# A change to a kernel

A Trainium2 kernel in Tile. Each change is traced through the code before it is run; then its result is given, and at the end why.

## The inputs

From the reference program:

~~~python
D_MODEL = 1024
BATCH = 1
SEQ = 2048
DEPTH = 1
MIX_WIDTH = D_MODEL
SB_WIDTH = D_MODEL // 2
SB_HEADS = 8
SB_HEAD_DIM = SB_WIDTH // SB_HEADS
POOL_WIDTH = MIX_WIDTH - SB_WIDTH
POOL_WINDOWS = (2, 4, 8, 16)
POOL_GROUPS = len(POOL_WINDOWS)
POOL_GROUP_DIM = POOL_WIDTH // POOL_GROUPS
IN_WIDTH = 3 * SB_WIDTH + POOL_WIDTH
D_FF = -(-8 * D_MODEL // (3 * 256)) * 256
Q_BLOCK = 128
N_MOD = 6
EPS = 1e-6
kernel_name = "hybrid_stickbreak_pool_block"
_drawn_inputs = setup_inputs
def setup_inputs(seed: int = 0) -> dict:
    key = jax.random.key(seed)
    ks = jax.random.split(key, 16)
    f32 = jnp.float32
    def nrm(k, shape, fan_in):
        return jax.random.normal(k, shape, f32) * fan_in ** -0.5
    def gain(k):
        return 1.0 + 0.05 * jax.random.normal(k, (DEPTH, D_MODEL), f32)
    return {
        "x": jax.random.normal(ks[0], (BATCH, SEQ, D_MODEL), f32),
        "c": jax.random.normal(ks[1], (BATCH, D_MODEL), f32),
        "w_cond": nrm(ks[2], (DEPTH, D_MODEL, N_MOD * D_MODEL), D_MODEL),
        "b_cond": 0.01 * jax.random.normal(ks[3], (DEPTH, N_MOD * D_MODEL), f32),
        "g_mix_pre": gain(ks[4]),
        "g_mix_post": gain(ks[5]),
        "w_in": nrm(ks[6], (DEPTH, D_MODEL, IN_WIDTH), D_MODEL),
        "w_pool": nrm(ks[7], (DEPTH, POOL_GROUPS, POOL_GROUP_DIM, POOL_GROUP_DIM), POOL_GROUP_DIM),
        "pool_scale": 1.0 + 0.1 * jax.random.normal(ks[8], (DEPTH, POOL_WIDTH), f32),
        "w_out": nrm(ks[9], (DEPTH, MIX_WIDTH, D_MODEL), MIX_WIDTH),
        "g_ffn_pre": gain(ks[10]),
        "g_ffn_post": gain(ks[11]),
        "w_gate": nrm(ks[12], (DEPTH, D_MODEL, D_FF), D_MODEL),
        "w_up": nrm(ks[13], (DEPTH, D_MODEL, D_FF), D_MODEL),
        "w_down": nrm(ks[14], (DEPTH, D_FF, D_MODEL), D_FF),
    }
def setup_inputs(seed=0):
    import zlib
    import numpy as np
    out = dict(_drawn_inputs(seed))
    spreads = {}
    factors = {'b_cond': 3.724}
    for name, (base, spread) in spreads.items():
        noise = np.random.default_rng([zlib.crc32(name.encode()), seed]).standard_normal(out[name].shape)
        drawn = base * np.exp(spread * noise) if base else spread * noise
        out[name] = __import__('jax').numpy.asarray(drawn.astype(out[name].dtype))
    for name, factor in factors.items():
        out[name] = (out[name] * factor).astype(out[name].dtype)
    return out
~~~

## The kernel

This version passes the check below.

~~~python
from contextlib import ExitStack
import concourse.bass as bass
import concourse.tile as tile
from concourse import mybir
from concourse.masks import make_identity
from concourse._compat import with_exitstack
F32 = mybir.dt.float32
F32R = mybir.dt.float32r
AF = mybir.ActivationFunctionType
ALU = mybir.AluOpType
ET = mybir.EngineType
PSUM = bass.MemoryType.PSUM
DRAM = bass.MemoryType.DRAM
P = 128
S = 2048
D = 1024
KC = D // P
HEADS = 8
DH = 64
SBW = 512
NG = 4
DFF = 2816
NF = DFF // P
TB = 512
NTB = S // TB
NT = S // P
EPS = 1e-6
NEG = -1e30
YGAP = 3
CGAP = 1
T1 = 1
T1S = 4
WT = 4
LAG = 2
OFF = 7
ZB, WB = 3, 2
@with_exitstack
def block_kernel(ctx, tc, x, c, w_cond, b_cond, g_mix_pre, g_mix_post, w_in, w_pool,
                 pool_scale, w_out, g_ffn_pre, g_ffn_post, w_gate, w_up, w_down, out):
    nc = tc.nc
    WOS = 1
    xf = x[0]
    of = out[0]
    w_cond, w_in, w_out = w_cond[0], w_in[0], w_out[0]
    w_gate, w_up, w_down = w_gate[0], w_up[0], w_down[0]
    w_pool = w_pool[0]
    def raw(ap):
        return ap.bitcast(F32)
    def split(hi, lo, src, low=nc.vector):
        nc.scalar.copy(hi, src)
        low.tensor_tensor(lo, src, raw(hi), ALU.subtract)
    def rows(w):
        return w.rearrange("(kc p) n -> p kc n", p=P)
    def mm3(ps, terms, first=True, last=True):
        n = len(terms)
        for i, ((lh, ll), (rh, rl)) in enumerate(terms):
            nc.tensor.matmul(ps, lh, rh, start=first and i == 0, stop=False)
            nc.tensor.matmul(ps, lh, rl, start=False, stop=False)
            nc.tensor.matmul(ps, ll, rh, start=False, stop=last and i == n - 1)
    def open_pool(stack, name, bufs=1, side=None):
        kw = {"side": side} if side else {}
        return stack.enter_context(tc.tile_pool(name=name, bufs=bufs, reuse_waits="tile", **kw))
    dram = ctx.enter_context(tc.tile_pool(name="dram", bufs=1, space=DRAM))
    const = ctx.enter_context(tc.tile_pool(name="const", bufs=1))
    def dt(name, shape):
        return dram.tile(shape, F32, tag=name, name=name)
    qd = [[dt(f"qd{i}_{tb}", [2, P, TB]) for tb in range(NTB)] for i in range(4)]
    kd = [[dt(f"kd{i}_{tb}", [2, P, TB]) for tb in range(NTB)] for i in range(4)]
    vd = [dt(f"vd{i}", [TB, HEADS, P]) for i in range(NTB)]
    mtd = [dt(f"mtd{i}", [KC, P, TB]) for i in range(NTB)]
    x1d = [dt(f"x1d{i}", [P, D]) for i in range(NT)]
    h2d = [dt(f"h2d{i}", [P, KC, P]) for i in range(NT // 2)]
    f0d = [dt(f"f0d{i}", [P, TB]) for i in range(NT // 2)]
    gmd = dt("gmd", [P, D])
    gfd = dt("gfd", [P, D])
    ident = const.tile([P, P], F32, tag="ident", name="ident")
    make_identity(nc, ident)
    mhalf = const.tile([P, 1], F32, tag="mhalf", name="mhalf")
    nc.vector.memset(mhalf, -0.5)
    mods = {n: const.tile([P, KC], F32, tag=n, name=n) for n in ("am", "bm", "af", "bf")}
    def rstd_of(pool, ss, name):
        v = pool.tile([P, 1], F32, tag="rs_v", bufs=2, name=f"{name}_v")
        nc.vector.tensor_scalar(v, ss, 1.0 / D, EPS, ALU.mult, ALU.add)
        r = pool.tile([P, 1], F32, tag="rs_r", bufs=2, name=f"{name}_r")
        nc.gpsimd.tensor_tensor(r, v, mhalf, ALU.pow)
        return r
    def modulated_t(pool, new_ps, xs, a, b, name):
        for half in range(2):
            pt = new_ps(f"{name}_pt{half}")
            for j in range(4):
                kc = 4 * half + j
                nc.tensor.transpose(pt[:, j * P:(j + 1) * P], xs[:, kc * P:(kc + 1) * P], ident)
            h32 = pool.tile([P, 4, P], F32, tag="h32", bufs=4 if pool is tokp else 2, name=f"{name}_h{half}")
            for j in range(4):
                kc = 4 * half + j
                if half:
                    nc.scalar.activation(h32[:, j, :], pt[:, j * P:(j + 1) * P], AF.Identity,
                                         bias=b[:, kc:kc + 1], scale=a[:, kc:kc + 1])
                else:
                    nc.vector.tensor_scalar(h32[:, j, :], pt[:, j * P:(j + 1) * P],
                                            a[:, kc:kc + 1], b[:, kc:kc + 1], ALU.mult, ALU.add)
            yield slice(4 * half, 4 * half + 4), h32
    ph1 = ExitStack()
    order = ExitStack()
    order.enter_context(tc.manual_schedule(engines={ET.PE, ET.Activation, ET.DVE, ET.Pool}))
    psp = ph1.enter_context(tc.tile_pool(name="ps1", bufs=2, space=PSUM, reuse_waits="tile"))
    c1 = open_pool(ph1, "c1")
    wst = open_pool(ph1, "wst", bufs=2)
    up = open_pool(ph1, "up")
    def psum(tag, bufs, name):
        return psp.tile([P, TB], F32, tag=tag, bufs=bufs, name=name)
    turn = [0]
    def mm_ps(name, alone=False):
        turn[0] += 1
        return z_ps(name) if turn[0] % 2 and not alone else psum("mm", 1, name)
    z_ps = lambda name: psum("z", ZB, name)
    t_ps = lambda name: psum("wt", WB, name)
    av_ps = lambda name: psum("av", 2, name)
    ident_r = c1.tile([P, P], F32R, tag="ident_r", name="ident_r")
    nc.vector.tensor_copy(ident_r, ident)
    ones = c1.tile([P, P], F32, tag="ones", name="ones")
    nc.vector.memset(ones, 1.0)
    neg32 = c1.tile([P, P], F32, tag="neg32", name="neg32")
    nc.gpsimd.memset(neg32, 0.0)
    nc.gpsimd.affine_select(out=neg32, in_=neg32, compare_op=ALU.is_gt, fill=NEG, base=0,
                            pattern=[[-1, P]], channel_multiplier=1)
    neg_r = c1.tile([P, P], F32R, tag="neg_r", name="neg_r")
    nc.vector.tensor_copy(neg_r, neg32)
    rcnt = c1.tile([P, 16], F32, tag="rcnt", name="rcnt")
    for j in range(16):
        nc.gpsimd.memset(rcnt[:, j:j + 1], 1.0 / (j + 1))
    colv = c1.tile([P, 68], F32, tag="colv", name="colv")
    cs = c1.tile([P, KC], F32, tag="cs", name="cs")
    wp = [(c1.tile([P, P], F32R, tag=f"wph{g}", name=f"wph{g}"),
           c1.tile([P, P], F32R, tag=f"wpl{g}", name=f"wpl{g}")) for g in range(NG)]
    halo = [c1.tile([P, 16], F32, tag=f"halo{g}", name=f"halo{g}") for g in range(NG)]
    hts = ExitStack()
    ha = open_pool(hts, "ha", side="right")
    hb = open_pool(hts, "hb", side="right")
    pro = ExitStack()
    hc = open_pool(pro, "hc", side="right")
    tokp = open_pool(pro, "tok", bufs=2, side="right")
    condst = ExitStack()
    cond = open_pool(condst, "cond", bufs=2, side="right")
    ht = {}
    lows = []
    c_sb = cond.tile([P, KC], F32, tag="c", bufs=1, name="c_sb")
    nc.sync.dma_start(c_sb, c[0].rearrange("(p kc) -> p kc", p=P))
    vrows = cond.tile([P, P], F32, tag="vrows", bufs=1, name="vrows")
    nc.sync.dma_start(vrows[0:48, :], b_cond[0].rearrange("(r q) -> r q", q=P))
    nc.sync.dma_start(vrows[48:56, :], g_mix_pre[0].rearrange("(r q) -> r q", q=P))
    nc.sync.dma_start(vrows[56:64, :], g_ffn_pre[0].rearrange("(r q) -> r q", q=P))
    nc.sync.dma_start(vrows[64:68, :], pool_scale[0].rearrange("(r q) -> r q", q=P))
    nc.scalar.activation(cs, c_sb, AF.Sigmoid)
    nc.vector.tensor_tensor(cs, cs, c_sb, ALU.mult)
    tv = t_ps("tv")
    nc.tensor.transpose(tv[:, 0:68], vrows[0:68, :], ident[0:68, 0:68])
    nc.vector.tensor_copy(colv, tv[:, 0:68])
    wc_rows = w_cond.rearrange("(p kc) n -> p kc n", p=P)
    def cond_step(acc, part, kc):
        wc = cond.tile([P, D], F32, tag="wc", bufs=4, name=f"wc{part}_{kc}")
        nc.sync.dma_start(wc, wc_rows[:, kc, part * D:(part + 1) * D])
        if kc == 0:
            nc.vector.tensor_scalar_mul(acc, wc, cs[:, 0:1])
        elif part > 1 and kc % 2:
            nc.scalar.mul(wc, wc, cs[:, kc:kc + 1])
            nc.gpsimd.tensor_tensor(acc, acc, wc, ALU.add)
        else:
            nc.vector.scalar_tensor_tensor(acc, wc, cs[:, kc:kc + 1], acc, ALU.mult, ALU.add)
    def new_acc(part):
        return cond.tile([P, D], F32, tag="acc", bufs=2, name=f"acc{part}")
    def column_part(acc, part, dst):
        ps = t_ps(f"cp{part}")
        for kc in range(KC):
            nc.tensor.matmul(ps[:, kc:kc + 1], acc[:, kc * P:(kc + 1) * P], ones[:, 0:1],
                             start=True, stop=True)
        nc.vector.tensor_tensor(dst, ps[:, 0:KC], colv[:, part * KC:(part + 1) * KC], ALU.add)
    def scale_part(acc, part, dst, g0):
        column_part(acc, part, dst)
        nc.vector.scalar_tensor_tensor(dst, dst, 1.0, colv[:, g0:g0 + KC], ALU.add, ALU.mult)
    def gate_part(acc, part, g_post, dst):
        g = cond.tile([1, D], F32, tag="grow", bufs=1, name=f"gr{part}")
        nc.sync.dma_start(g, g_post)
        b = cond.tile([1, D], F32, tag="brow", bufs=1, name=f"br{part}")
        nc.sync.dma_start(b, b_cond[:, part * D:(part + 1) * D])
        o = cond.tile([P, D], F32, tag="wc", bufs=4, name=f"go{part}")
        for half in range(2):
            cols = slice(half * TB, (half + 1) * TB)
            ps = z_ps(f"gp{part}_{half}")
            nc.tensor.matmul(ps, ones, acc[:, cols], start=True, stop=False)
            nc.tensor.matmul(ps, ones[0:1, :], b[0:1, cols], start=False, stop=True)
            pg = z_ps(f"gg{part}_{half}")
            nc.tensor.matmul(pg, ones[0:1, :], g[0:1, cols], start=True, stop=True)
            nc.scalar.copy(o[:, cols], ps)
            nc.vector.tensor_tensor(o[:, cols], o[:, cols], pg, ALU.mult)
        nc.sync.dma_start(dst, o)
    def rest_of_cond():
        for part in (2, 3, 4, 5):
            acc = new_acc(part)
            for kc in range(KC):
                yield lambda: cond_step(acc, part, kc)
            for _ in range(CGAP):
                yield lambda: None
            if part == 2:
                yield lambda: gate_part(acc, part, g_mix_post, gmd)
            elif part == 3:
                yield lambda: column_part(acc, part, mods["bf"])
            elif part == 4:
                yield lambda: scale_part(acc, part, mods["af"], 56)
            else:
                yield lambda: gate_part(acc, part, g_ffn_post, gfd)
    def normed_rows(tb, j, xs=None):
        t0 = tb * TB + j * P
        xt = tokp.tile([P, D], F32, tag="xt", name=f"xt{tb}_{j}")
        nc.sync.dma_start(xt, xf[t0:t0 + P, :])
        if xs is None:
            xs = tokp.tile([P, D], F32, tag="xs", name=f"xs{tb}_{j}")
        ss = tokp.tile([P, 1], F32, tag="ss", name=f"ss{tb}_{j}")
        nc.scalar.activation(xs, xt, AF.Square, accum_out=ss)
        r = rstd_of(tokp, ss, f"x{tb}_{j}")
        nc.vector.tensor_scalar_mul(xs, xt, r)
        return xs
    def new_tokens(tb):
        pool = {0: ha, 1: hc, 2: hb, 3: ha}[tb]
        ht[tb] = (pool.tile([P, KC, TB], F32R, tag="hi", name=f"hth{tb}"),
                  pool.tile([P, KC, TB], F32R, tag="lo", name=f"htl{tb}"))
    def put_tokens(tb, j, xs):
        hi, lo = ht[tb]
        cols = slice(j * P, (j + 1) * P)
        for kcs, h32 in modulated_t(tokp, t_ps, xs, mods["am"], mods["bm"], f"x{tb}_{j}"):
            eng = nc.gpsimd if kcs.start == 0 else nc.vector
            def low(h=hi[:, kcs, cols], l=lo[:, kcs, cols], src=h32, eng=eng):
                nc.scalar.copy(h, src)
                eng.tensor_tensor(l, src, raw(h), ALU.subtract)
            lows.append(low)
            if len(lows) > 1:
                lows.pop(0)()
            yield
        if j == 3:
            lows.pop(0)()
    def token_ops(tb, into=None):
        new_tokens(tb)
        xs = normed_rows(tb, 0, into and into[0])
        yield
        for j in range(4):
            nxt = normed_rows(tb, j + 1, into and into[j + 1]) if j < 3 else None
            yield from put_tokens(tb, j, xs)
            xs = nxt
    def store_qk(tb, ps, dst, name):
        eh = wst.tile([P, TB], F32R, tag="eh", bufs=1, name=f"{name}_{tb}h")
        el = wst.tile([P, TB], F32R, tag="el", bufs=1, name=f"{name}_{tb}l")
        split(eh, el, ps)
        nc.sync.dma_start(dst[tb][0], raw(eh))
        nc.sync.dma_start(dst[tb][1], raw(el))
    def pool_ops(tb, ps, g):
        win = 2 << g
        u = up.tile([P, 16 + TB], F32, tag="u", name=f"u{g}_{tb}")
        def take():
            nc.scalar.copy(u[:, 16:], ps)
            nc.gpsimd.tensor_copy(u[:, 0:16], halo[g])
            nc.gpsimd.tensor_copy(halo[g], u[:, TB:TB + 16])
        yield take
        prev, step, ahead, n = u, 1, 1, 0
        while step < win:
            cur = up.tile([P, 16 + TB], F32, tag=f"us{n % 2}", name=f"us{g}_{tb}_{step}")
            yield lambda: nc.vector.tensor_tensor(cur[:, ahead:], prev[:, ahead:],
                                                  prev[:, ahead - step:16 + TB - step], ALU.add)
            prev, step, ahead, n = cur, 2 * step, ahead + 2 * step, n + 1
        m = up.tile([P, TB], F32, tag="um", name=f"um{g}_{tb}")
        def mean():
            nc.vector.scalar_tensor_tensor(m, prev[:, 16:], 1.0 / win, u[:, 16:], ALU.mult, ALU.subtract)
            if tb == 0:
                first = up.tile([P, 16], F32, tag="uf", name=f"uf{g}")
                nc.vector.tensor_tensor(first[:, 0:win], prev[:, 16:16 + win], rcnt[:, 0:win], ALU.mult)
                nc.vector.tensor_tensor(m[:, 0:win], first[:, 0:win], u[:, 16:16 + win], ALU.subtract)
        yield mean
        mh = up.tile([P, TB], F32R, tag="umh", name=f"umh{g}_{tb}")
        ml = up.tile([P, TB], F32R, tag="uml", name=f"uml{g}_{tb}")
        yield lambda: split(mh, ml, m)
        def finish():
            py = t_ps(f"y{g}_{tb}")
            mm3(py, [(wp[g], (mh, ml))])
            y = up.tile([P, TB], F32, tag="um", name=f"uy{g}_{tb}")
            nc.vector.tensor_scalar_mul(y, py, colv[:, 64 + g:65 + g])
            nc.sync.dma_start(mtd[tb][4 + g], y)
        yield finish
    small, urgent, delayed = [], [], []
    def run_small():
        for d in delayed:
            d[0] -= 1
        if delayed and delayed[0][0] <= 0:
            delayed.pop(0)[1]()
        if urgent:
            urgent.pop(0)()
        elif small:
            op = next(small[0], None)
            if op is None:
                small.pop(0)
                run_small()
            elif op.__name__ == "finish":
                delayed.append([YGAP, op])
            else:
                op()
    base = {"q": 0, "k": SBW, "u": 3 * SBW}
    def chunk_load(chunk, th):
        kind, m = chunk
        nm = f"w{kind}{m}_{th}"
        w32 = wst.tile([P, KC, P], F32, tag="w32", name=f"{nm}_32")
        n0 = base[kind] + m * P
        nc.sync.dma_start(w32, rows(w_in)[:, :, n0:n0 + P])
        return (w32, wst.tile([P, KC, P], F32R, tag="wh", name=f"{nm}_h"),
                wst.tile([P, KC, P], F32R, tag="wl", name=f"{nm}_l"))
    def chunk_split(c, part):
        ks = slice(2 * part, 2 * part + 2)
        split(c[1][:, ks, :], c[2][:, ks, :], c[0][:, ks, :], nc.gpsimd)
    def pieces(th, chunks, tasks, loaded):
        loaded = dict(enumerate(loaded))
        for i, (n, tb) in enumerate(tasks):
            kind, m = chunks[n]
            hi, lo = ht[tb]
            nxt = tasks[i + 1][0] if i + 1 < len(tasks) else n
            if nxt != n and nxt not in loaded:
                loaded[nxt] = chunk_load(chunks[nxt], th)
                coming = loaded[nxt]
            else:
                coming = None
            w = loaded[n]
            ps = mm_ps(f"{kind}{m}_{tb}", th == 1)
            for k in range(KC):
                mm3(ps, [((w[1][:, k, :], w[2][:, k, :]), (hi[:, k, :], lo[:, k, :]))],
                    first=k == 0, last=k == KC - 1)
                if coming and k % 2 == 0:
                    chunk_split(coming, k // 2)
                if k == KC - 1:
                    if kind == "u":
                        ops = pool_ops(tb, ps, m)
                        urgent.append(next(ops))
                        small.append(ops)
                    else:
                        urgent.append(lambda a=(tb, ps, (qd if kind == "q" else kd)[m], f"{kind}{m}"): store_qk(*a))
                run_small()
                yield
            if th == 1:
                yield
    def v_pieces(wvs, pool):
        for tb in range(NTB):
            hi, lo = ht[tb]
            for j in range(4):
                ps = mm_ps(f"v{tb}_{j}")
                cols = slice(j * P, (j + 1) * P)
                for k in range(KC):
                    mm3(ps, [((hi[:, k, cols], lo[:, k, cols]), (wvs[0][:, k, :], wvs[1][:, k, :]))],
                        first=k == 0, last=k == KC - 1)
                    if k == KC - 1:
                        urgent.append(lambda a=(tb, j, ps, pool): store_v(*a))
                    run_small()
                    yield
    def store_v(tb, j, ps, pool):
        ve = pool.tile([P, HEADS, 2, DH], F32R, tag="ve", bufs=1, name=f"ve{tb}_{j}")
        split(ve[:, :, 0, :], ve[:, :, 1, :], ps.rearrange("p (h d) -> p h d", d=DH))
        nc.sync.dma_start(vd[tb][j * P:(j + 1) * P], raw(ve.rearrange("p h l d -> p h (l d)")))
    def drain_small():
        while small or urgent or delayed:
            run_small()
    def weave(main, sides):
        for n, _ in enumerate(main):
            for ops, first, every in sides:
                if n >= first and (n - first) % every == 0:
                    next(ops, None)
        for ops, _, _ in sides:
            for _ in ops:
                pass
    def rest_of_cond_ops():
        for op in rest_of_cond():
            op()
            yield
    chunks = [("u", g) for g in range(NG)] + [(kind, hp) for hp in range(4) for kind in "qk"]
    early = [hb.tile([P, 4, D], F32, tag=tag, name=f"early_{tag}") for tag in ("hi", "lo")]
    for g in range(NG):
        nc.gpsimd.memset(halo[g], 0.0)
    new_tokens(0)
    ready = [normed_rows(0, j, early[0][:, j, :]) for j in range(4)]
    loaded = [chunk_load(chunks[0], 0)]
    acc0, acc1 = new_acc(0), new_acc(1)
    for kc in range(KC):
        cond_step(acc0, 0, kc)
        if kc % 2:
            chunk_split(loaded[0], kc // 2)
    column_part(acc0, 0, mods["bm"])
    for kc in range(KC):
        cond_step(acc1, 1, kc)
    scale_part(acc1, 1, mods["am"], 48)
    loaded.append(chunk_load(chunks[1], 0))
    for j in range(4):
        for _ in put_tokens(0, j, ready[j]):
            pass
    for g in range(NG):
        w32 = cond.tile([P, P], F32, tag="wp32", name=f"wp32_{g}")
        nc.sync.dma_start(w32, w_pool[g])
        split(wp[g][0], wp[g][1], w32, nc.gpsimd)
    tasks = [(0, 0), (1, 0), (0, 1), (1, 1)] + [(n, tb) for n in range(2, len(chunks)) for tb in range(2)]
    token1 = token_ops(1, [early[1][:, j, :] for j in range(4)])
    next(token1)
    split1 = (chunk_split(loaded[1], part) for part in range(4))
    wvs = []
    def v_weight_ops():
        condst.close()
        pool = open_pool(pro, "wv", bufs=2, side="right")
        wvs.extend((pool, pool.tile([P, KC, SBW], F32R, tag="wvh", bufs=1, name="wvh"),
                    pool.tile([P, KC, SBW], F32R, tag="wvl", bufs=1, name="wvl")))
        for j in range(4):
            cols = slice(j * P, (j + 1) * P)
            w32 = pool.tile([P, KC, P], F32, tag="wv32", bufs=1, name=f"wv32_{j}")
            nc.sync.dma_start(w32, rows(w_in)[:, :, 2 * SBW + j * P:2 * SBW + (j + 1) * P])
            yield
            for part in range(4):
                ks = slice(2 * part, 2 * part + 2)
                split(wvs[1][:, ks, cols], wvs[2][:, ks, cols], w32[:, ks, :])
                yield
    weave(pieces(0, chunks, tasks, loaded),
          [(split1, 0, 1), (token1, T1S, T1), (rest_of_cond_ops(), 26, 3), (token_ops(2), 100, 6), (v_weight_ops(), 150, 2)])
    drain_small()
    weave(v_pieces(wvs[1:], wvs[0]), [(token_ops(3), 34, 4)])
    drain_small()
    pro.close()
    att = open_pool(ph1, "att", bufs=2)
    kv = {}
    def block_loads(h, tb):
        hp, j = h // 2, h % 2
        r = slice(j * DH, (j + 1) * DH)
        kt = att.tile([P, TB], F32R, tag="kt", bufs=6, name=f"kt{h}_{tb}")
        vt = att.tile([P, 4, P], F32R, tag="vt", bufs=6, name=f"vt{h}_{tb}")
        kv[h, tb] = kt, vt
        qt = att.tile([P, 2, TB], F32R, tag="qt", name=f"qt{h}_{tb}")
        for l in range(2):
            half = slice(l * DH, (l + 1) * DH)
            nc.sync.dma_start(raw(qt[half]), qd[hp][tb][:, r, :].rearrange("l d t -> d l t"))
            nc.sync.dma_start(raw(kt[half]), kd[hp][tb][l, r, :])
        nc.sync.dma_start(raw(vt), vd[tb][:, h, :].rearrange("(b p) e -> p b e", p=P))
        return qt
    qts, prevs, avs, wss = {}, {}, {}, {}
    def weights_step(u, i):
        h, tb, sc = u
        diag = sc == tb
        kt, qt = kv[h, sc][0], qts[h, tb]
        L = (i + 1) * P if diag else TB
        nm = f"{h}_{tb}_{sc}_{i}"
        z = z_ps(f"z{nm}")
        keys = kt[:, 0:L]
        nc.tensor.matmul(z[:, 0:L], qt[:, 0, i * P:(i + 1) * P], keys, start=True, stop=False)
        nc.tensor.matmul(z[:, 0:L], qt[:, 1, i * P:(i + 1) * P], keys, start=False, stop=not diag)
        if diag:
            nc.tensor.matmul(z[:, i * P:L], ident_r, neg_r, start=False, stop=True)
        sg = att.tile([P, TB], F32, tag="sg", bufs=5, name=f"sg{nm}")
        nc.scalar.activation(sg[:, 0:L], z[:, 0:L], AF.Sigmoid, scale=0.125)
        nc.scalar.activation(z[:, 0:L], z[:, 0:L], AF.Sigmoid, scale=-0.125)
        pr = att.tile([P, TB + 1], F32, tag="pr", bufs=6, name=f"pr{nm}")
        if diag:
            nc.vector.memset(pr[:, L:L + 1], 1.0)
        else:
            nc.vector.tensor_copy(pr[:, L:L + 1], prevs[i][:, 0:1])
        nc.vector.tensor_tensor_scan(pr[:, 0:L][:, ::-1], z[:, 0:L][:, ::-1], sg[:, 0:L],
                                     pr[:, L:L + 1], ALU.mult, ALU.bypass)
        w = att.tile([P, TB], F32, tag="w", bufs=OFF + 4, name=f"w{nm}")
        nc.gpsimd.tensor_tensor(w[:, 0:L], sg[:, 0:L], pr[:, 1:L + 1], ALU.mult)
        prevs[i] = pr
        wss.setdefault(u, []).append(w)
    def turn_step(u, b):
        h, tb, sc = u
        i0 = b if sc == tb else 0
        lo0 = i0 * P
        nm = f"{h}_{tb}_{sc}_{b}"
        wt = t_ps(f"wt{nm}")
        for i in range(i0, 4):
            nc.tensor.transpose(wt[:, i * P:(i + 1) * P], wss[u][i][:, b * P:(b + 1) * P], ident)
        wh = att.tile([P, TB], F32R, tag="wth", bufs=WT, name=f"wth{nm}")
        wl = att.tile([P, TB], F32R, tag="wtl", bufs=WT, name=f"wtl{nm}")
        split(wh[:, lo0:], wl[:, lo0:], wt[:, lo0:])
        return wh, wl, lo0
    def values_step(u, b, wh, wl, lo0):
        h, tb, sc = u
        hp, j = h // 2, h % 2
        first = sc == tb and b == 0
        last = sc == 0 and b == 3
        if first:
            avs[h, tb] = av_ps(f"av{h}_{tb}")
        av = avs[h, tb]
        vb = kv[h, sc][1][:, b, :]
        nc.tensor.matmul(av[:, lo0:], vb, wh[:, lo0:], start=first, stop=False)
        nc.tensor.matmul(av[:, lo0:], vb, wl[:, lo0:], start=False, stop=last)
        if last:
            o1 = att.tile([DH, TB], F32, tag="o1", bufs=1, name=f"o1_{h}_{tb}")
            nc.scalar.copy(o1, av[DH:P, :])
            nc.vector.tensor_tensor(o1, av[0:DH, :], o1, ALU.add)
            nc.sync.dma_start(mtd[tb][hp, j * DH:(j + 1) * DH, :], o1)
    def unit_loads(u):
        h, tb, sc = u
        if sc == tb:
            qts[h, tb] = block_loads(h, tb)
    chunks = []
    for hp in range(4):
        chunks += [("q", hp), ("k", hp)]
        chunks += [("u", g) for g in {1: (0, 1), 3: (2, 3)}.get(hp, ())]
    def fillers():
        first = chunk_load(chunks[0], 1)
        for part in range(4):
            chunk_split(first, part)
        yield from pieces(1, chunks, [(n, tb) for n in range(len(chunks)) for tb in (2, 3)], [first])
        while small or urgent or delayed:
            run_small()
            yield
    fill = fillers()
    N_PIECES = 9 * 2 * len(chunks) + 10
    units = [(h, tb, sc) for h in range(HEADS) for tb in range(NTB) for sc in range(tb, -1, -1)]
    area = [2.5 if tb == sc else 4.0 for _, tb, sc in units]
    wo, wo_next = None, 0
    END = 74
    START = 34
    for _ in range(START):
        next(fill)
    taken = START
    steps = [(u, i) for u in units for i in range(4)]
    wo32 = []
    def wo_load():
        k = len(wo32)
        if k < KC:
            w32 = wst.tile([P, D], F32, tag="w32", name=f"wo32_{k}")
            nc.sync.dma_start(w32, w_out[k * P:(k + 1) * P, :])
            wo32.append(w32)
    def wo_piece():
        nonlocal wo_next
        k, part = divmod(wo_next, 4)
        if part == 0:
            wo_load()
        cols = slice(part * 256, (part + 1) * 256)
        split(wo[k][0][:, cols], wo[k][1][:, cols], wo32[k][:, cols], (nc.gpsimd, nc.vector)[part % 2])
        wo_next += 1
    waiting = []
    spent = 0.0
    for n in range(len(steps) + OFF):
        if n < len(steps):
            u, i = steps[n]
            if i == 0:
                unit_loads(u)
            weights_step(u, i)
            spent += 2.5 if u[1] == u[2] else 4.0
        if len(waiting) > LAG:
            values_step(*waiting.pop(0))
        if n >= OFF:
            u, b = steps[n - OFF]
            waiting.append((u, b, *turn_step(u, b)))
        goal = START + (N_PIECES - START) * spent / (4 * sum(area[:END]))
        while fill is not None and taken < goal:
            taken += 1
            if next(fill, 0) == 0:
                fill = None
        if fill is None and wo is None:
            wo = [(pool.tile([P, 4, D], F32R, tag="hi", name=f"wo_{pool.name}h"),
                   pool.tile([P, 4, D], F32R, tag="lo", name=f"wo_{pool.name}l")) for pool in (hb, ha)]
            wo = [(wo[k // 4][0][:, k % 4, :], wo[k // 4][1][:, k % 4, :]) for k in range(KC)]
            wo_load()
        elif wo is not None and wo_next < 4 * KC and n % WOS == 0:
            wo_piece()
    for a in waiting:
        values_step(*a)
    while wo_next < 4 * KC:
        wo_piece()
    order.close()
    ph1.close()
    psf = ctx.enter_context(tc.tile_pool(name="psf", bufs=8, space=PSUM, reuse_waits="tile"))
    f_ps = lambda name: psf.tile([P, TB], F32, tag="mm", name=name)
    ring = open_pool(ctx, "ring", bufs=2)
    SBT = S // 2
    NTS = SBT // P
    def ring_w(src, n):
        w32 = ring.tile([P, KC * P], F32, tag="w32", name=f"{n}_32")
        nc.sync.dma_start(w32.rearrange("p (k n) -> p k n", k=src.shape[1]), src)
        wh = ring.tile([P, KC * P], F32R, tag="wh", name=f"{n}_h")
        wl = ring.tile([P, KC * P], F32R, tag="wl", name=f"{n}_l")
        split(wh, wl, w32)
        return [w.rearrange("p (k n) -> p k n", k=src.shape[1]) for w in (wh, wl)]
    def new_h2(stack, sb):
        pool = open_pool(stack, f"h2{sb}")
        return (pool.tile([P, KC, SBT], F32R, tag="hi", name=f"h2h{sb}"),
                pool.tile([P, KC, SBT], F32R, tag="lo", name=f"h2l{sb}"))
    h2st = ExitStack()
    op0 = open_pool(h2st, "op0")
    h2 = new_h2(h2st, 0)
    op2st = ExitStack()
    op = open_pool(op2st, "op2", bufs=2)
    gm = op.tile([P, D], F32, tag="gm", bufs=1, name="gm")
    nc.sync.dma_start(gm, gmd)
    def mix(T):
        tb, cols = T // 4, slice((T % 4) * P, (T % 4 + 1) * P)
        pool = op if T % 2 else op0
        m32 = op0.tile([P, KC, P], F32, tag="m32", bufs=1, name=f"m32_{T}")
        nc.sync.dma_start(m32, mtd[tb][:, :, cols].rearrange("k p t -> p k t"))
        mh = pool.tile([P, KC, P], F32R, tag="mh", bufs=1, name=f"mh_{T}")
        ml = pool.tile([P, KC, P], F32R, tag="ml", bufs=1, name=f"ml_{T}")
        split(mh, ml, m32)
        xt = op.tile([P, D], F32, tag="xt", bufs=3, name=f"xr{T}")
        nc.sync.dma_start(xt, xf[T * P:(T + 1) * P, :])
        pss = []
        for nh in range(2):
            ps = f_ps(f"mix{T}_{nh}")
            cs2 = slice(nh * TB, (nh + 1) * TB)
            mm3(ps, [((mh[:, k, :], ml[:, k, :]), (wo[k][0][:, cs2], wo[k][1][:, cs2])) for k in range(KC)])
            pss.append(ps)
        return xt, pss
    def after_mix(T, xt, pss):
        ss = op.tile([P, 2], F32, tag="ss", name=f"mss{T}")
        x1 = op.tile([P, D], F32, tag="x1", name=f"x1_{T}")
        halves = [slice(nh * TB, (nh + 1) * TB) for nh in range(2)]
        for nh in range(2):
            nc.scalar.activation(x1[:, halves[nh]], pss[nh], AF.Square, accum_out=ss[:, nh:nh + 1])
        nc.vector.tensor_tensor(ss[:, 0:1], ss[:, 0:1], ss[:, 1:2], ALU.add)
        r = rstd_of(op, ss[:, 0:1], f"mr{T}")
        for nh in range(2):
            nc.vector.scalar_tensor_tensor(x1[:, halves[nh]], pss[nh], r, gm[:, halves[nh]], ALU.mult, ALU.mult)
            nc.gpsimd.tensor_tensor(x1[:, halves[nh]], x1[:, halves[nh]], xt[:, halves[nh]], ALU.add)
        nc.sync.dma_start(x1d[T], x1)
        xs = op.tile([P, D], F32, tag="xt", bufs=3, name=f"x1s{T}")
        s2 = op.tile([P, 1], F32, tag="s2", name=f"s2_{T}")
        nc.scalar.activation(xs, x1, AF.Square, accum_out=s2)
        r2 = rstd_of(op, s2, f"fr{T}")
        nc.vector.tensor_scalar_mul(xs, x1, r2)
        return xs
    def put_h2(T, xs):
        cols = slice(T * P, (T + 1) * P)
        for kcs, h32 in modulated_t(op, f_ps, xs, mods["af"], mods["bf"], f"f{T}"):
            if T < NTS:
                split(h2[0][:, kcs, cols], h2[1][:, kcs, cols], h32)
            else:
                nc.sync.dma_start(h2d[T - NTS][:, kcs, :], h32)
    late = []
    for T in range(NT):
        m = mix(T)
        if T == NT - 1:
            hts.close()
        late.append((T, after_mix(T, *m)))
        if len(late) > 1:
            put_h2(*late.pop(0))
    def gate_up_mm(sb, h2, f):
        pss = []
        for wname, src in (("g", w_gate), ("u", w_up)):
            wh, wl = ring_w(rows(src)[:, :, f * P:(f + 1) * P], f"w{wname}{sb}_{f}")
            for tb in range(2):
                cols = slice(tb * TB, (tb + 1) * TB)
                ps = f_ps(f"ff{wname}{sb}_{f}_{tb}")
                mm3(ps, [((wh[:, k, :], wl[:, k, :]), (h2[0][:, k, cols], h2[1][:, k, cols])) for k in range(KC)])
                pss.append(ps)
        return pss
    def gate_up_act(sb, f, pss, G, tmp):
        for tb in range(2):
            s = tmp.tile([P, TB], F32, tag="s", bufs=2, name=f"s{sb}_{f}_{tb}")
            nc.scalar.activation(s, pss[tb], AF.Silu)
            nc.vector.tensor_tensor(G[:, f, tb * TB:(tb + 1) * TB], s, pss[2 + tb], ALU.mult)
    def down(sb, G, tmp, dn, between=None):
        gf = dn.tile([P, D], F32, tag="gf", bufs=1, name=f"gf{sb}")
        nc.sync.dma_start(gf, gfd)
        ss = dn.tile([P, NTS, 2], F32, tag="fss", bufs=1, name=f"fss{sb}")
        wd_rows = w_down.rearrange("(f p) n -> p f n", p=P)
        def first_half(t, ps):
            y = dn.tile([P, D], F32, tag="y", bufs=(2, 5)[sb], name=f"y0{sb}_{t}")
            nc.vector.tensor_copy(y[:, 0:TB], ps)
            nc.sync.dma_start(f0d[t], y[:, 0:TB])
            nc.scalar.activation(y[:, TB:], y[:, 0:TB], AF.Square, accum_out=ss[:, t, 0:1])
            nc.vector.tensor_scalar(ss[:, t, 0:1], ss[:, t, 0:1], 1.0 / D, EPS, ALU.mult, ALU.add)
        def fetch(t):
            x1 = dn.tile([P, D], F32, tag="x1", name=f"x1b{sb}_{t}")
            nc.sync.dma_start(x1, x1d[sb * NTS + t])
            y = dn.tile([P, D], F32, tag="y", bufs=(2, 5)[sb], name=f"y1{sb}_{t}")
            nc.sync.dma_start(y[:, 0:TB], f0d[t])
            return x1, y
        def norm(t, ps, x1, y):
            nc.scalar.activation(y[:, TB:], ps, AF.Square, accum_out=ss[:, t, 1:2])
            nc.vector.scalar_tensor_tensor(ss[:, t, 1:2], ss[:, t, 1:2], 1.0 / D, ss[:, t, 0:1], ALU.mult, ALU.add)
            nc.gpsimd.tensor_tensor(ss[:, t, 0:1], ss[:, t, 1:2], mhalf, ALU.pow)
        def finish(t, ps, x1, y):
            T = sb * NTS + t
            r = ss[:, t, 0:1]
            nc.vector.scalar_tensor_tensor(y[:, TB:], ps, r, gf[:, TB:], ALU.mult, ALU.mult)
            nc.vector.tensor_tensor(y[:, TB:], y[:, TB:], x1[:, TB:], ALU.add)
            nc.sync.dma_start(of[T * P:(T + 1) * P, TB:], y[:, TB:])
            nc.vector.scalar_tensor_tensor(y[:, 0:TB], y[:, 0:TB], r, gf[:, 0:TB], ALU.mult, ALU.mult)
            add = nc.vector if T == NT - 1 else nc.gpsimd
            add.tensor_tensor(y[:, 0:TB], y[:, 0:TB], x1[:, 0:TB], ALU.add)
            nc.sync.dma_start(of[T * P:(T + 1) * P, 0:TB], y[:, 0:TB])
        def g_split(pool, bufs, f, th):
            cols = slice(th * TB, (th + 1) * TB)
            gh = pool.tile([P, TB], F32R, tag="gh", bufs=bufs, name=f"gh{sb}_{nh}_{f}_{th}")
            gl = pool.tile([P, TB], F32R, tag="gl", bufs=bufs - 1, name=f"gl{sb}_{nh}_{f}_{th}")
            split(gh, gl, G[:, f, cols])
            return gh, gl
        def add_block(ps, i, f, g, w):
            cols = slice(i * P, (i + 1) * P)
            mm3(ps, [((g[0][:, cols], g[1][:, cols]), (w[0][:, f % 2, :], w[1][:, f % 2, :]))],
                first=f == 0, last=f == NF - 1)
        for nh in range(2):
            pss = [f_ps(f"dn{sb}_{nh}_{t}") for t in range(NTS)]
            held = 4 if sb == 1 and nh == 1 else 0
            kept = []
            for fp in range(NF // 2):
                w = ring_w(wd_rows[:, 2 * fp:2 * fp + 2, nh * TB:(nh + 1) * TB], f"wd{sb}_{nh}_{fp}")
                for f in (2 * fp, 2 * fp + 1):
                    if f >= NF - held:
                        kept.append((f, [g_split(dn, 2 * held + 1, f, th) for th in range(2)], w))
                        continue
                    for th in range(2):
                        g = g_split(tmp, 3, f, th)
                        for i in range(4):
                            add_block(pss[4 * th + i], i, f, g, w)
            if nh == 0 and between is not None:
                between()
            if nh == 0:
                for t in range(NTS):
                    first_half(t, pss[t])
                continue
            ahead = (1, 5)[sb]
            ready = [fetch(t) for t in range(ahead)]
            late = []
            with tc.manual_schedule(engines={ET.Activation, ET.DVE, ET.Pool}) if sb == 1 else ExitStack():
                for t in range(NTS):
                    for f, g, w in kept:
                        add_block(pss[t], t % 4, f, g[t // 4], w)
                    norm(t, pss[t], *ready[0])
                    late.append((t, pss[t], *ready.pop(0)))
                    if len(late) > sb:
                        finish(*late.pop(0))
                    if t + ahead < NTS:
                        ready.append(fetch(t + ahead))
                for a in late:
                    finish(*a)
    gst = ExitStack()
    first = gate_up_mm(0, h2, 0)
    put_h2(*late.pop(0))
    op2st.close()
    tmp = open_pool(gst, "tmp", side="right")
    gpool = open_pool(gst, "G", side="right")
    for sb in range(2):
        G = gpool.tile([P, NF, SBT], F32, tag="G", name=f"G{sb}")
        for f in range(NF):
            gate_up_act(sb, f, first if sb == f == 0 else gate_up_mm(sb, h2, f), G, tmp)
        h2st.close()
        with ExitStack() as dst:
            if sb == 0:
                h2st = ExitStack()
                h2 = new_h2(h2st, 1)
            dn = open_pool(dst, f"dn{sb}", bufs=(1, 5)[sb])
            def load_h2():
                for t in range(NTS):
                    hs = dn.tile([P, D], F32, tag="y", bufs=(2, 5)[sb], name=f"h2s{t}").rearrange("p (k t) -> p k t", k=KC)
                    nc.sync.dma_start(hs, h2d[t])
                    split(h2[0][:, :, t * P:(t + 1) * P], h2[1][:, :, t * P:(t + 1) * P], hs)
            down(sb, G, tmp, dn, load_h2 if sb == 0 else None)
    h2st.close()
    gst.close()
_INS = ["x", "c", "w_cond", "b_cond", "g_mix_pre", "g_mix_post", "w_in", "w_pool", "pool_scale",
        "w_out", "g_ffn_pre", "g_ffn_post", "w_gate", "w_up", "w_down"]
_OUT = ((1, S, D), "float32")
def kernel(**inputs):
    import numpy as _np
    import concourse.bacc as _bacc
    from concourse.bass_utils import run_bass_kernel_spmd as _run
    nc = _bacc.Bacc("TRN2", target_bir_lowering=False, num_devices=1)
    arrays, args = {}, []
    for name in _INS:
        a = _np.ascontiguousarray(inputs[name])
        arrays[f"in_{name}_dram"] = a
        args.append(nc.dram_tensor(f"in_{name}_dram", a.shape, mybir.dt.from_np(a.dtype), kind="ExternalInput").ap())
    o = nc.dram_tensor("out_0_dram", _OUT[0], F32, kind="ExternalOutput").ap()
    with tile.TileContext(nc) as tc:
        block_kernel(tc, *args, o)
    r = _run(nc, [arrays], core_ids=[0])
    return r.results[0]["out_0_dram"]
~~~

## The check

Each version is built for the chip and then run in the instruction-level simulator with its race detector on. The run must end, and the outputs must be finite and agree with the reference within bounds. A version can fail by a data race, a semaphore race, a deadlock, NaN or inf, wrong values, a read of memory that it has not written, or a refusal by the build. The simulator fills memory that was never written with NaN and refuses most reads of bytes that still belong to an earlier tile. Tile gives a tile its slot at its first write; tiles of one tag take their slots in the order in which the code first writes them, while other ready work may be reordered; a deadlock over slots is found when the kernel is built. The race detector takes semaphore waits and drains, with what follows from them, as order. Queue order serves between TensorE's matmuls and transposes, except in the row-tile case below; on another engine it does not order a compute instruction's write after an earlier compute instruction's read, whatever the distance. It also counts as data races, when nothing orders them, two engines on one PSUM bank and 32-partition quadrant, reads included; two matmuls from different row tiles of one tiling mode into one bank and quadrant; and two Pool instructions in which different Q7 cores both read or both write the same 16 partitions, the cores being counted from each operand's start partition. A wait on an engine's compute instruction covers its earlier compute instructions. Most reads of SBUF or PSUM bytes last written under another tensor's name are refused, padding included.

## Change 1, to the kernel above

~~~diff
--- before.py
+++ after.py
@@ -90,7 +90,7 @@
             for j in range(4):
                 kc = 4 * half + j
                 nc.tensor.transpose(pt[:, j * P:(j + 1) * P], xs[:, kc * P:(kc + 1) * P], ident)
-            h32 = pool.tile([P, 4, P], F32, tag="h32", bufs=4 if pool is tokp else 2, name=f"{name}_h{half}")
+            h32 = pool.tile([P, 4, P], F32, tag="h32", bufs=2, name=f"{name}_h{half}")
             for j in range(4):
                 kc = 4 * half + j
                 if half:
@@ -178,6 +178,22 @@
     def scale_part(acc, part, dst, g0):
         column_part(acc, part, dst)
         nc.vector.scalar_tensor_tensor(dst, dst, 1.0, colv[:, g0:g0 + KC], ALU.add, ALU.mult)
+    wc_halves = w_cond.rearrange("(p kc) (b n) -> p kc b n", p=P, n=TB)
+    def modulation_step(acc, half, kc):
+        wc = cond.tile([P, D], F32, tag="wc", bufs=4, name=f"wm{half}_{kc}")
+        nc.sync.dma_start(wc.rearrange("p (b n) -> p b n", b=2), wc_halves[:, kc, half:half + 3:2, :])
+        if kc == 0:
+            nc.vector.tensor_scalar_mul(acc, wc, cs[:, 0:1])
+        else:
+            nc.vector.scalar_tensor_tensor(acc, wc, cs[:, kc:kc + 1], acc, ALU.mult, ALU.add)
+    def modulation(acc, half):
+        ps = t_ps(f"mod{half}")
+        for i in range(KC):
+            nc.tensor.matmul(ps[:, i:i + 1], acc[:, i * P:(i + 1) * P], ones[:, 0:1], start=True, stop=True)
+        am, bm = (mods[n][:, 4 * half:4 * half + 4] for n in ("am", "bm"))
+        nc.vector.tensor_tensor(bm, ps[:, 0:4], colv[:, 4 * half:4 * half + 4], ALU.add)
+        nc.vector.tensor_tensor(am, ps[:, 4:8], colv[:, KC + 4 * half:KC + 4 * half + 4], ALU.add)
+        nc.vector.scalar_tensor_tensor(am, am, 1.0, colv[:, 48 + 4 * half:52 + 4 * half], ALU.add, ALU.mult)
     def gate_part(acc, part, g_post, dst):
         g = cond.tile([1, D], F32, tag="grow", bufs=1, name=f"gr{part}")
         nc.sync.dma_start(g, g_post)
@@ -224,28 +240,38 @@
         pool = {0: ha, 1: hc, 2: hb, 3: ha}[tb]
         ht[tb] = (pool.tile([P, KC, TB], F32R, tag="hi", name=f"hth{tb}"),
                   pool.tile([P, KC, TB], F32R, tag="lo", name=f"htl{tb}"))
-    def put_tokens(tb, j, xs):
-        hi, lo = ht[tb]
-        cols = slice(j * P, (j + 1) * P)
-        for kcs, h32 in modulated_t(tokp, t_ps, xs, mods["am"], mods["bm"], f"x{tb}_{j}"):
-            eng = nc.gpsimd if kcs.start == 0 else nc.vector
-            def low(h=hi[:, kcs, cols], l=lo[:, kcs, cols], src=h32, eng=eng):
-                nc.scalar.copy(h, src)
-                eng.tensor_tensor(l, src, raw(h), ALU.subtract)
-            lows.append(low)
-            if len(lows) > 1:
-                lows.pop(0)()
-            yield
-        if j == 3:
+    def half_tile(tb, j, half, xs):
+        pt = t_ps(f"x{tb}_{j}_pt{half}")
+        h32 = tokp.tile([P, 4, P], F32, tag="h32", bufs=4, name=f"x{tb}_{j}_h{half}")
+        for i in range(4):
+            kc = 4 * half + i
+            nc.tensor.transpose(pt[:, i * P:(i + 1) * P], xs[:, kc * P:(kc + 1) * P], ident)
+        on_act = (j + half) % 2
+        for i in range(4):
+            kc = 4 * half + i
+            a, b = mods["am"][:, kc:kc + 1], mods["bm"][:, kc:kc + 1]
+            if on_act:
+                nc.scalar.activation(h32[:, i, :], pt[:, i * P:(i + 1) * P], AF.Identity, bias=b, scale=a)
+            else:
+                nc.vector.tensor_scalar(h32[:, i, :], pt[:, i * P:(i + 1) * P], a, b, ALU.mult, ALU.add)
+        hi, lo = (t[:, 4 * half:4 * half + 4, j * P:(j + 1) * P] for t in ht[tb])
+        lows.append(lambda: split(hi, lo, h32, nc.vector if on_act else nc.gpsimd))
+        if len(lows) > 1:
             lows.pop(0)()
-    def token_ops(tb, into=None):
+    def flush_lows():
+        while lows:
+            lows.pop(0)()
+    def token_ops(tb):
         new_tokens(tb)
-        xs = normed_rows(tb, 0, into and into[0])
+        xs = normed_rows(tb, 0)
         yield
         for j in range(4):
-            nxt = normed_rows(tb, j + 1, into and into[j + 1]) if j < 3 else None
-            yield from put_tokens(tb, j, xs)
+            nxt = normed_rows(tb, j + 1) if j < 3 else None
+            for half in range(2):
+                half_tile(tb, j, half, xs)
+                yield
             xs = nxt
+        flush_lows()
     def store_qk(tb, ps, dst, name):
         eh = wst.tile([P, TB], F32R, tag="eh", bufs=1, name=f"{name}_{tb}h")
         el = wst.tile([P, TB], F32R, tag="el", bufs=1, name=f"{name}_{tb}l")
@@ -313,11 +339,14 @@
     def chunk_split(c, part):
         ks = slice(2 * part, 2 * part + 2)
         split(c[1][:, ks, :], c[2][:, ks, :], c[0][:, ks, :], nc.gpsimd)
-    def pieces(th, chunks, tasks, loaded):
+    def proj_piece(ps, w, tb, k):
+        hi, lo = ht[tb]
+        mm3(ps, [((w[1][:, k, :], w[2][:, k, :]), (hi[:, k, :], lo[:, k, :]))],
+            first=k == 0, last=k == KC - 1)
+    def pieces(th, chunks, tasks, loaded, begun={}):
         loaded = dict(enumerate(loaded))
         for i, (n, tb) in enumerate(tasks):
             kind, m = chunks[n]
-            hi, lo = ht[tb]
             nxt = tasks[i + 1][0] if i + 1 < len(tasks) else n
             if nxt != n and nxt not in loaded:
                 loaded[nxt] = chunk_load(chunks[nxt], th)
@@ -325,11 +354,13 @@
             else:
                 coming = None
             w = loaded[n]
-            ps = mm_ps(f"{kind}{m}_{tb}", th == 1)
-            for k in range(KC):
-                mm3(ps, [((w[1][:, k, :], w[2][:, k, :]), (hi[:, k, :], lo[:, k, :]))],
-                    first=k == 0, last=k == KC - 1)
-                if coming and k % 2 == 0:
+            half_done = (n, tb) in begun
+            ps = begun[n, tb] if half_done else mm_ps(f"{kind}{m}_{tb}", th == 1)
+            for k in range(KC // 2 if half_done else 0, KC):
+                proj_piece(ps, w, tb, k)
+                if coming and half_done:
+                    chunk_split(coming, k - KC // 2)
+                elif coming and k % 2 == 0:
                     chunk_split(coming, k // 2)
                 if k == KC - 1:
                     if kind == "u":
@@ -379,29 +410,64 @@
     for g in range(NG):
         nc.gpsimd.memset(halo[g], 0.0)
     new_tokens(0)
-    ready = [normed_rows(0, j, early[0][:, j, :]) for j in range(4)]
+    new_tokens(1)
+    ready = [[normed_rows(0, j, early[0][:, j, :]) for j in range(4)], []]
     loaded = [chunk_load(chunks[0], 0)]
-    acc0, acc1 = new_acc(0), new_acc(1)
+    def norm_next():
+        j = len(ready[1])
+        ready[1].append(normed_rows(1, j, early[1][:, j, :]))
+    acc = new_acc("a")
     for kc in range(KC):
-        cond_step(acc0, 0, kc)
+        modulation_step(acc, 0, kc)
         if kc % 2:
             chunk_split(loaded[0], kc // 2)
-    column_part(acc0, 0, mods["bm"])
-    for kc in range(KC):
-        cond_step(acc1, 1, kc)
-    scale_part(acc1, 1, mods["am"], 48)
     loaded.append(chunk_load(chunks[1], 0))
+    modulation(acc, 0)
     for j in range(4):
-        for _ in put_tokens(0, j, ready[j]):
+        half_tile(0, j, 0, ready[0][j])
+    flush_lows()
+    norm_next()
+    norm_next()
+    begun = {t: psum("mm" if t == (0, 0) else "z", 1 if t == (0, 0) else ZB, f"u{t[0]}_{t[1]}")
+             for t in ((0, 0), (1, 0), (0, 1), (1, 1))}
+    def first_k(n, tb):
+        for k in range(KC // 2):
+            proj_piece(begun[n, tb], loaded[n], tb, k)
+            yield
+    acc = new_acc("b")
+    for k, _ in enumerate(first_k(0, 0)):
+        chunk_split(loaded[1], k)
+    half_tile(1, 0, 0, ready[1][0])
+    half_tile(1, 1, 0, ready[1][1])
+    for kc in range(3):
+        modulation_step(acc, 1, kc)
+    norm_next()
+    norm_next()
+    for k, _ in enumerate(first_k(1, 0)):
+        if k == 1:
+            modulation_step(acc, 1, 3)
+    half_tile(1, 2, 0, ready[1][2])
+    half_tile(1, 3, 0, ready[1][3])
+    flush_lows()
+    for kc in range(4, KC):
+        modulation_step(acc, 1, kc)
+    for n in range(2):
+        for _ in first_k(n, 1):
             pass
+    modulation(acc, 1)
+    for j in range(4):
+        half_tile(0, j, 1, ready[0][j])
+    flush_lows()
     for g in range(NG):
         w32 = cond.tile([P, P], F32, tag="wp32", name=f"wp32_{g}")
         nc.sync.dma_start(w32, w_pool[g])
         split(wp[g][0], wp[g][1], w32, nc.gpsimd)
+    def second_halves():
+        for j in range(4):
+            half_tile(1, j, 1, ready[1][j])
+            yield
+        flush_lows()
     tasks = [(0, 0), (1, 0), (0, 1), (1, 1)] + [(n, tb) for n in range(2, len(chunks)) for tb in range(2)]
-    token1 = token_ops(1, [early[1][:, j, :] for j in range(4)])
-    next(token1)
-    split1 = (chunk_split(loaded[1], part) for part in range(4))
     wvs = []
     def v_weight_ops():
         condst.close()
@@ -417,8 +483,8 @@
                 ks = slice(2 * part, 2 * part + 2)
                 split(wvs[1][:, ks, cols], wvs[2][:, ks, cols], w32[:, ks, :])
                 yield
-    weave(pieces(0, chunks, tasks, loaded),
-          [(split1, 0, 1), (token1, T1S, T1), (rest_of_cond_ops(), 26, 3), (token_ops(2), 100, 6), (v_weight_ops(), 150, 2)])
+    weave(pieces(0, chunks, tasks, loaded, begun),
+          [(second_halves(), 0, 1), (rest_of_cond_ops(), 12, 3), (token_ops(2), 86, 6), (v_weight_ops(), 136, 2)])
     drain_small()
     weave(v_pieces(wvs[1:], wvs[0]), [(token_ops(3), 34, 4)])
     drain_small()
~~~

### Trace

1. Hunks in order.
- `modulated_t`: `h32` becomes `bufs=2`.
- New `wc_halves`, `modulation_step` and `modulation`: tags `wc`, `acc`, `wt`; columns of `mods["am"]`, `mods["bm"]` and `colv`.
- `put_tokens` becomes `half_tile` and `flush_lows`: `wt` banks, `h32` with 4 slots, half of `ht[tb]`. `token_ops` loses `into`.
- `pieces` gains `begun` and `proj_piece`, and starts at k=4 when half done.
- The prologue is reordered: three `z` banks and the `mm` bank are held by four open groups.
- The weave starts move: 26 to 12, 100 to 86, 150 to 136; `split1` and `token1` go, `second_halves` comes.

2. `h32`: the remaining caller of `modulated_t` is `put_h2` with `op`, which already got 2. `half_tile` keeps 4 on `tokp`. Slots per tag and their sizes do not grow, so no space sum is needed.

3. Are the modulation columns right? 6144/512 gives 12 blocks. `half:half+3:2` takes blocks 0,2 for half 0 and 1,3 for half 1. Blocks 0,1 are part 0 (shift); 2,3 are part 1 (scale). So `acc[:, 0:512]` is the shift half and `acc[:, 512:]` the scale half. Column `ps[:, i]` for i=0..3 is shift kc=4*half+i, and i=4..7 is scale. Biases are `colv[:, 4*half...]` and `colv[:, KC+4*half...]`, the gain `colv[:, 48+4*half:52+4*half]`. For half 1 these are 4:8, 12:16 and 52:56, which match the old layout. The `p kc` split agrees with `c_sb`. The DMA shapes are [128,2,512] on both sides.

4. `modulation` writes eight one-column matmuls with `start=True` into one bank. The Trainium skill's PSUM page says `first_mm` clears bits and not data over the bank; nothing accumulates afterwards, so each column stands. The DVE adds take one PSUM and one SBUF input, which is legal.

5. Does any `half_tile` read modulation columns too early? After `modulation(acc, 0)` columns 0:4 exist. `half_tile(0,j,0)` and `half_tile(1,j,0)` read kc 0..3 only. The kc 4..7 readers, `half_tile(0,j,1)`, `second_halves` and `token_ops`, come after `modulation(acc, 1)`. Written first in each case.

6. `lows`: the lambda captures `hi`, `lo`, `h32` and `on_act` local to one call, so no late binding goes wrong. At most one stays pending, against 4 slots. `flush_lows` runs before `first_k(0,0)`, before `first_k(n,1)`, and before the weave. Thus `ht[0]` and `ht[1]` k=0..3 are written before `proj_piece` reads them.

7. The weights: `loaded[0]` is split in the eight-step loop (kc 1,3,5,7 give parts 0..3). `loaded[1]` is split during `first_k(0,0)` and read first by `first_k(1,0)`. Both complete in time.

8. The open groups: (0,0) in `mm`; (1,0), (0,1), (1,1) in the three `z` slots. Each has its own bank, so one group's `first_mm` cannot clear another's bits. `start` comes at k=0 and the stop at k=7. Transposes and `modulation` use `wt` only. No other `z` tile is wanted before these drain.

9. The weave by hand. The begun tasks take n=0..3, 4..7, 8..11 and 12..15. `second_halves` writes j=0..3 at n=0..3 and flushes at n=4. Task (0,1) first reads `ht[1]` k=4 at n=8, after the flush. Task (1,1) has `coming` = chunk 2: `chunk_split(coming, k - KC // 2)` gives parts 0..3 at n=12..15, read at n=16. Its `wh` slot is chunk 0's, last read at n=11.

10. Do the small operations still fit when a task has 4 trips and not 8? `u` lives in `up` with one slot. n=3 take g0/tb0; n=4 its step; n=5 mean; n=6 split; n=7 take g1/tb0 (the mean at 5 has passed). n=8 puts finish in `delayed`; n=9 pops and runs g1 step 1; n=10 runs finish g0 and g1 step 2. n=11 `urgent` runs take g0/tb1, which writes a new `u` while g1/tb0's mean is only issued at n=12. So the ACT copy is ahead in code order of the DVE read that frees its slot. Is that a cycle?

11. At n=11 ACT and Pool stop at that take. DVE's next work is the n=12 mean, with its `first` pair. It needs step 2 (DVE), `u1_0` (taken at n=7), and the `um` slot of y0_0, freed by a DMA after n=10. None of these lies behind the take on ACT or Pool, and PE for n=10 needs only older splits. DVE therefore reaches the mean and frees `u`. It is a stall across engines, with no cycle.

12. The second crossing: n=13 split g1/tb0, n=14 finish put in `delayed`, n=15 take g1/tb1. n=16 runs finish g1/tb0 and step 1 of g0/tb1; n=17 its mean. The n=15 take waits for the n=17 mean. DVE in between: the y multiply at n=16 needs `py` from PE. PE at n=16 first runs chunk 2, k=0, whose split was issued at n=12, ahead of the take; part 3 at n=15 is issued before `run_small` too. The cond step at n=15 puts `nc.scalar.mul` and a Pool add behind the take, but its first DVE consumer is kc=2 at n=18, after the mean. This closes by one trip.

13. Later takes: n=23 (previous mean at 22), n=31 (mean 29), n=39 (mean 36), n=47 (mean 44). No crossing. `umh`: splits at 6, 13, 18, 24 against finishes at 10, 16, 21, 27, so each finish reads its own pair. `um` alternates m and y in first-write order.

14. `z` after the prologue: u2_0 at n=16 takes the slot freed by the n=7 take. `gate_part` for part 2 comes at n=39, after that trip's `run_small` has emptied (3,0).

15. The cond pool closes at n=136; 40 operations from n=12 every 3 end at n=129. `token_ops(2)` flushes at n=140 of 176 trips and uses `tokp`, which stays open. `early` is last read at n=3, and `hb` is reused after 86. `acc` in the prologue does not touch the local `acc` of `rest_of_cond`.

16. Forecast: nothing found gives wrong data or an unordered access. The riskiest new access is the take at n=15 into the single `u` slot; it is closed because the mean at n=17 precedes on DVE the n=18 `scalar_tensor_tensor` that would depend on ACT. The residual risk is a slot deadlock, if the manual order binds across engines, which the printed lines do not show. A pass is expected.

Verdict before the run: it passes the check (chance of passing: 73 in 100).

### Result

The version passed the check.

## Why change 1 passed

A near version read memory that it had not written, or went out of bounds:

~~~text
RuntimeError: Attempt to read data for sbuf tensor wu2_0_h_740 (id: 127) accessed memory that's potentially conflicting with
  - wu0_0_h_276 (line 337, id: 56)
~~~

From that version to this one:

~~~diff
--- before.py
+++ after.py
@@ -359,5 +359,7 @@
             for k in range(KC // 2 if half_done else 0, KC):
                 proj_piece(ps, w, tb, k)
-                if coming and k % 2 == 0:
+                if coming and half_done:
+                    chunk_split(coming, k - KC // 2)
+                elif coming and k % 2 == 0:
                     chunk_split(coming, k // 2)
                 if k == KC - 1:
~~~

The easiest place to break was the splitting of chunk 2's weights. In `pieces`, only the fourth task, (1, 1), has a `coming` among the begun tasks, because `loaded` already holds chunks 0 and 1. That task is `half_done`, so its loop runs k = 4, 5, 6, 7. `chunk_split(coming, k - KC // 2)` then gives parts 0, 1, 2, 3, and all eight K-slices of the new `wh` and `wl` tiles are written before task (2, 0) reads k = 0.

The near version kept only `if coming and k % 2 == 0` with `chunk_split(coming, k // 2)`. Over k = 4 to 7 that fires at 4 and 6 and gives parts 2 and 3. Slices 0 to 3 of `wu2_0_h` are never written. Tag `wh` has two slots in `wst`, so the third chunk takes the slot of the first, and those bytes still belong to `wu0_0_h`, the pair the message names. The reader is likely the k = 0 matmul of task (2, 0); the message does not name the instruction.

The deciding rule comes from the check and the message: most reads of bytes last written under another tensor's name are refused, this one among them. In the kernel before the change each task ran k = 0 to 7, so the even trips gave all four parts.

On a chip. No chip run of this version is shown, and a pass in the simulator leaves that open.

The trace in hindsight. The forecast was right. Step 9 decided it: it found task (1, 1) to be the one with `coming` and counted `chunk_split(coming, k - KC // 2)` as parts 0..3 at n=12..15, read at n=16, which is the line the near version lacks. The trips of steps 10 to 13 recount the same, as do n=39, 129 and 140 of 176. Step 16 ranked the single `u` slot as riskiest, which the near run does not concern. Its doubt, "if the manual order binds across engines", rested on a guess; the build and simulator run ended without a deadlock, so it is settled for this version.

To carry over. When a change makes some trips of a loop start later, recount every side job keyed to the loop index, and check that all parts of the tile it fills are still written before the tile's first read.
